# A change to a kernel

A Trainium2 kernel in raw Bass. Each change is traced through the code before it is run; then its result is given, and at the end why.

## The inputs

From the reference program:

~~~python
D_MODEL = 1024
BATCH = 1
SEQ = 256
DEPTH = 1
MEM_LEN = 256
D_MIX = D_MODEL
D_RWKV = D_MIX // 2
D_CONV = D_MIX - D_RWKV
RWKV_HEAD = 64
RWKV_HEADS = D_RWKV // RWKV_HEAD
CONV_WIDTH = 31
DECAY_LORA = 64
AAA_LORA = 64
MV_LORA = 32
GATE_LORA = 128
XA_HEADS = 4
XA_HEAD_DIM = D_MODEL // XA_HEADS
D_FF = -(-8 * D_MODEL // (3 * 256)) * 256
RMS_EPS = 1e-6
LN_EPS = 1e-5
GN_EPS = 64e-5
DECAY_SCALE = math.exp(-0.5)
N_RWKV_COLS = 3 * D_RWKV + DECAY_LORA + AAA_LORA + GATE_LORA
N_IN_FIRST = 2 * D_CONV + N_RWKV_COLS
N_IN_REST = N_IN_FIRST + MV_LORA
DEPTH_2 = 2
N_MIXERS = 2
N_A_LAYERS = (DEPTH_2 + N_MIXERS - 1) // N_MIXERS
N_B_LAYERS = DEPTH_2 // N_MIXERS
ATTN_HEAD_DIM = 128
ATTN_HEADS = D_MODEL // ATTN_HEAD_DIM
MOBA_BLOCK = 256
MOBA_TOPK = 3
Q_CHUNK = 128
ROPE_THETA = 10000.0
SSM_EXPAND = 2
SSM_D_INNER = SSM_EXPAND * D_MODEL
SSM_HEAD_DIM = 64
SSM_HEADS = SSM_D_INNER // SSM_HEAD_DIM
SSM_GROUPS = 8
SSM_HEADS_PER_GROUP = SSM_HEADS // SSM_GROUPS
def setup_inputs(seed=0):
    out = dict(first_inputs(seed))
    for name, value in second_inputs(seed + 1).items():
        if name != "x":
            out[name + "_2"] = value
    return out
def setup_inputs(seed=0):
    import zlib
    import numpy as np
    out = dict(_drawn_inputs(seed))
    spreads = {}
    factors = {'conv_ln_b': 3.551,
     'k_k': 7.281,
     'lnx_b': 4.956,
     'ffn1_norm_2': 3.38,
     'ffn2_norm_2': 3.835,
     'attn_q_norm_2': 8.0,
     'attn_k_norm_2': 8.0,
     'ssm_conv_b_2': 4.496,
     'ssm_norm_2': 8.103}
    for name, (base, spread) in spreads.items():
        noise = np.random.default_rng([zlib.crc32(name.encode()), seed]).standard_normal(out[name].shape)
        drawn = base * np.exp(spread * noise) if base else spread * noise
        out[name] = __import__('jax').numpy.asarray(drawn.astype(out[name].dtype))
    for name, factor in factors.items():
        out[name] = (out[name] * factor).astype(out[name].dtype)
    return out
~~~

## The kernel

This version passes the check below. Parts that the changes do not touch are left out, as marked.

~~~python
import math
from collections import namedtuple
from contextlib import ExitStack
import concourse.bass as bass
from concourse import mybir
F32 = mybir.dt.float32
F32R = mybir.dt.float32r
I32 = mybir.dt.int32
ALU = mybir.AluOpType
ACT = mybir.ActivationFunctionType
AX = mybir.AxisListType
P = 128
T = 256
TT = T // P
D = 1024
KC = D // P
FF = 2816
NB = FF // 256
# ... lines 19 to 23 left out
H = 4
# ... lines 25 to 29 left out
FIRST = {}
_n = 0
for _name, _count in STREAM:
    FIRST[_name] = _n
# ... lines 34 to 51 left out
def build_program(nc, W, cols, rows, post_gains, consts, x_in, mem_in, pos_in, out):
    with ExitStack() as ctx:
# ... lines 54 to 58 left out
        w_hi = sb("w_hi", H * 1024, F32R)[:].rearrange("p (h n) -> p h n", n=1024)
        w_lo = sb("w_lo", H * 1024, F32R)[:].rearrange("p (h n) -> p h n", n=1024)
        h_hi = sb("h_hi", KC * T, F32R)[:].rearrange("p (c t) -> p c t", c=KC)
        h_lo = sb("h_lo", KC * T, F32R)[:].rearrange("p (c t) -> p c t", c=KC)
        g_hi = sb("g_hi", 1024, F32R)[:].rearrange("p (q j t) -> p q j t", q=2, j=2)
        g_lo = sb("g_lo", 1024, F32R)[:].rearrange("p (q j t) -> p q j t", q=2, j=2)
        X = sb("x_resid", TT * D)[:].rearrange("p (t d) -> p t d", t=TT)
        xn_t = sb("x_normed", TT * D)
        xn = xn_t[:].rearrange("p (t d) -> p t d", t=TT)
        sg_t = sb("silu_gate", 1024)
        sg = sg_t[:].rearrange("p (q n) -> p q n", q=2)
        post_gain = sb("post_gain", D)
# ... lines 71 to 81 left out
        PS = ctx.enter_context(nc.psum_tensor("PS", [P, 8, 512], F32))
# ... lines 83 to 93 left out
        used_small = [0]
        def sm(n):
            used_small[0] += n
# ... lines 97 to 103 stand in the diff
            return arena[:, at:at + words]
        o = 0
        pin_r = region(o, 3598); o += 3598
# ... lines 107 to 169 left out
        posf, trig, turns = sm(TT), sm(256), sm(256)
        nmax, psum_, rsum = sm(8), sm(8), sm(8)
        qkms, qkstd, qkr = sm(32), sm(32), sm(32)
        dta_r, dt_, dte, aexp = sm(64), sm(64), sm(64), sm(32)
        dta = dta_r.rearrange("p (t h) -> p t h", t=TT)
        nacs, dec0, eacs = sm(64), sm(32), sm(32)
        cvar, cstd, crstd, bst, bag = sm(2), sm(2), sm(2), sm(12), sm(4)
        ymean, ynvar, ynstd, ynrstd = sm(16), sm(16), sm(16), sm(16)
        ysms, ysstd, ysr = sm(16), sm(16), sm(16)
        NAMES = ("half_done hi_ready lo_ready hT_hi g_mult g_hi_ready yf_ready yf_hi o_hi o_ready ysT_hi "
                 "conv1_ready rounded_ready warm_ready x_part y_first g_dx dsplit_hi gain_loaded gain_read "
                 "params_loaded x_loaded mem_loaded pos_loaded out_stored dve_step ssq_ready ms_ready "
                 "std_ready xn_ready xT_ready hT_ready silu_ready act_ready yssq_ready yms_ready ystd_ready "
                 "pad_ready pin_ready glu_ready q_mixed lora_ready wa_done g_done decay_ready a_ready g_ready "
                 "kmT_ready vm_ready kkraw_ready kksq_ready kksum_done kkmax_ready bonus_in bonus_sum_done "
                 "ab_ready tok_done tok_ready gram_done gram_ready invq_done invq_ready invx_done inv_ready "
# ... lines 186 to 192 stand in the diff
                 "g_yev ys_sq ys_ms ys_std ysn_ready ysT_done ysT_ready").split()
        S = namedtuple("Signals", NAMES)(*[sem(n) for n in NAMES])
        loaded = [sem(f"loaded{r}") for r in range(R)]
        def done(eng, name, slot, i=0):
            eng.wait_ge(S.half_done, LOOP * i + 2 * (FIRST[name] + slot) + 2)
        def ffn_half(f, kind, b):
            at = {"G": 3 * b - 1 if b else 0, "U": 3 * b if b else 1, "D": 3 * b + 4 if b < NB - 1 else 32}[kind]
            return 2 * (FIRST[f"ffn{f}"] + at)
# ... lines 201 to 203 left out
        def _(pool):
            tt = nc.gpsimd.tensor_tensor
            c16 = lambda ap: ap.rearrange("p (s t) -> p s t", s=16)
            for k in range(3):
                if k:
                    pool.wait_ge(S.gain_read, k)
                else:
                    pool.wait_ge(S.pin_ready, 1)
                pool.dma_start(post_gain[:], post_gains[k:k + 1, :].broadcast_to([P, D])).then_inc(S.gain_loaded, 16)
                if k == 0:
                    for n in range(7):
# ... lines 215 to 220 left out
                        tt(tshift.rearrange("p (c t) -> p c t", c=2), pin[:, n % 4, :, 0:T], pin[:, n % 4, :, 1:T + 1],
                            ALU.subtract).then_inc(S.diff_ready, 1)
                    pool.wait_ge(S.bonus_in, 1)
                    pool.wait_ge(S.scan_done, 1)
# ... lines 225 to 227 left out
                    pool.wait_ge(S.kk_used, 1)
# ... lines 229 to 236 left out
            for q, src in enumerate((q_r, k_r)):
                s4 = src.rearrange("p (t h d) -> p t h d", t=TT, h=8)
                w2 = rt2.rearrange("p (t h d) -> p t h d", t=TT, h=8)
                pool.wait_ge(S.qk_normed, q + 1)
# ... lines 241 to 246 left out
                last.then_inc(S.sin_ready, 1)
            pool.wait_ge(S.rows_loaded, 16)
# ... lines 249 to 257 left out
            for n in range(2 * G):
                g, t = n // 2, n % 2
                b = n % 2
                gs = slice(g * 256, (g + 1) * 256)
# ... lines 262 to 273 left out
                if n >= 2:
                    gate(n - 2)
            gate(2 * G - 2)
# ... lines 277 to 283 stand in the diff
                sp.dma_start(raw[:, 2 * n:2 * n + 2, :], W3[n]).then_inc(loaded[n], 16)
            with sp.Fori(1, NSLOTS // R) as i:
                for r in range(R):
                    sp.wait_ge(S.lo_ready, i * (2 * R) + (2 * r + 2 - 2 * R))
                    sp.dma_start(raw[:, 2 * r:2 * r + 2, :], W3[i * R + r]).then_inc(loaded[r], 16)
# ... lines 289 to 310 stand in the diff
                return mm(out, lhs[1], rhs[0], start=False, stop=stop)
            def feat_half(n, bank, j, i=0, normed=None):
                pe.wait_ge(S.lo_ready, LOOP * i + n + 1)
                for c in range(KC):
                    if normed is not None and c % 2 == 0:
                        pe.wait_ge(S.hT_ready, 8 * normed + c + 2)
                    cs = slice(c * P, (c + 1) * P)
                    last = products(PS[:, bank, j * T:(j + 1) * T], (w_hi[:, n % H, cs], w_lo[:, n % H, cs]),
                                    (h_hi[:, c, :], h_lo[:, c, :]), c == 0, c == KC - 1)
                last.then_inc(S.half_done, 1)
# ... lines 321 to 327 stand in the diff
                    for h in range(2):
# ... lines 329 to 343 stand in the diff
                    if b >= 2:
                        pe.wait_ge(S.act_ready, ii * 2 + (NB * f + b - 1))
                    feat_slot(ffn_half(f, "G", b), 4 + 2 * (b % 2), i, None if b else k)
# ... lines 347 to 355 stand in the diff
                with pe.Fori(0, (NB - 3) // 2) as i:
                    for b in (1, 2):
                        gate_up(b + 1, i, i)
                        down(b, i, i)
                gate_up(NB - 1)
                down(NB - 2)
                down(NB - 1)
            def attention(a, src_q, src_k, src_v, dtiles, first, causal):
                for h in range(4):
                    for t in range(TT):
                        keys = P if causal and t == 0 else T
                        out_ = PS[:, h, t * T:t * T + keys]
                        if causal:
                            mm(PS[:, h, t * T + t * P:t * T + (t + 1) * P], future_r, ident_r, start=True, stop=False)
                            parts = [slice(t * P, (t + 1) * P)] + ([slice(0, P)] if t else [])
                        else:
                            parts = [slice(0, T)]
# ... lines 373 to 406 left out
            pe.wait_ge(S.consts_loaded, 16)
# ... lines 408 to 484 left out
            for g in range(NCK):
# ... lines 486 to 515 left out
                for c in range(4):
# ... lines 517 to 519 left out
                    for h in (2 * c, 2 * c + 1):
                        hs = slice(h * 64, (h + 1) * 64)
                        mm(PS[cp:cp + 64, 2, hs], RKT[cp:cp + 64, hs], V_t[cp:cp + 64, t, hs], start=g == 0,
                           stop=False)
                        last = mm(PS[cp:cp + 64, 2, hs], RBT[cp:cp + 64, hs], U[cp:cp + 64, hs], start=False,
# ... lines 525 to 537 left out
                    last = nc.tensor.transpose(PS[:, 6 + c // 2, at:at + P], tmp[:, t * 512 + c * P:t * 512 + (c + 1) * P],
                                               ident)
            last.then_inc(S.cnT_done, 1)
# ... lines 541 to 547 stand in the diff
                for t in range(TT):
                    at = c % 2 * T + t * P
# ... lines 550 to 556 stand in the diff
                    pe.wait_ge(S.hT_ready, 16)
                if n >= 2:
                    pe.wait_ge(S.kmT_ready, n - 1)
                feat_slot(2 * (FIRST["km"] + n), 4 + n % 2)
            pe.wait_ge(S.x_part, 4)
            rows_matrix("vm", 0)
            pe.wait_ge(S.kmT_ready, 4)
            norm(2)
            pe.wait_ge(S.vm_ready, 4)
            for n in range(4):
                feat_slot(2 * (FIRST["wq"] + n), n, 0, None if n else 2)
# ... lines 568 to 570 left out
            rows_matrix("wo", 4, last_of_x=True)
            norm(3)
# ... lines 573 to 606 left out
            for t in range(TT):
                for c in range(KC):
                    ts = slice(t * P, (t + 1) * P)
# ... lines 610 to 622 left out
            for n in range(16):
                bank = [4, 5, 6, 7][n % 4]
# ... lines 625 to 628 left out
            for n in range(10):
# ... lines 630 to 633 left out
                for q in range(4):
                    if n < 8:
                        src = xsT[:, n % 4 * 4 + q, n // 4 * P:(n // 4 + 1) * P]
                    else:
                        src = bcT[:, (n - 8) * 4 + q, 0:P]
# ... lines 639 to 688 left out
                last.then_inc(S.ysT_done, 1)
            for n in range(4):
# ... lines 691 to 700 stand in the diff
            ffn(4)
        @block.scalar
        def _(act):
            A = nc.scalar.activation
            cursor = [0]
            def split(last, i=0):
                while cursor[0] <= min(last, 2 * NSLOTS - 1):
                    n = cursor[0]
                    if n % 2 == 0:
                        act.wait_ge(loaded[n // 2 % R], i * (16 * LOOP // 2 // R) + 16 * (n // 2 // R + 1))
                    if n >= H:
                        act.wait_ge(S.half_done, LOOP * i + n - H + 1)
                    A(w_hi[:, n % H, :], raw[:, n % (2 * R), :], ACT.Copy).then_inc(S.hi_ready, 1)
                    cursor[0] += 1
            def when_done(name, slot):
                split(2 * (FIRST[name] + slot) + 4)
                done(act, name, slot)
# ... lines 718 to 751 stand in the diff
                    split(n + 4, i)
                    act.wait_ge(S.half_done, LOOP * i + n + 2)
                    if b >= 2:
                        act.wait_ge(S.act_ready, ii * 2 + (NB * f + b - 1))
                    A(sg[:, b % 2, :], PS[:, 4 + 2 * (b % 2), :], ACT.Silu).then_inc(S.silu_ready, 1)
                    split(n + 7, i)
                    act.wait_ge(S.g_mult, ii * 2 + (NB * f + b + 1))
                    A(g_hi[:, b % 2, :, :].rearrange("p j t -> p (j t)"), sg[:, b % 2, :], ACT.Copy)\
# ... lines 760 to 762 left out
                with act.Fori(0, (NB - 3) // 2) as i:
                    for b in (2, 3):
                        silu(b, i, i)
                cursor[0] += LOOP * ((NB - 3) // 2 - 1)
# ... lines 767 to 773 stand in the diff
                    for t in range(TT):
                        keys, s = (P if causal and t == 0 else T), 2 * h + t
                        last = A(prob[:, s, 0:keys], PS[:, h, t * T:t * T + keys], ACT.Exp, bias=nmax[:, s:s + 1],
                                 scale=scale, accum_out=psum_[:, s:s + 1])
                    last.then_inc(S.exp_ready, 1)
                for h in range(4):
# ... lines 780 to 784 left out
                    parts = [(0, 0), (1, P)] if causal else [(0, 0), (1, 0)]
                    for m, t0 in parts:
                        last = A(probT[:, h - 1, m, t0:T], PS[:, 3 + h, m * T + t0:(m + 1) * T], ACT.Copy)
                    last.then_inc(S.probT_ready, 1)
            act.dma_start(ctab[:], consts).then_inc(S.consts_loaded, 16)
            act.dma_start(ptab[:], cols).then_inc(S.params_loaded, 16)
            act.dma_start(rtab[:], rows.broadcast_to([P, NR_])).then_inc(S.rows_loaded, 16)
# ... lines 792 to 798 stand in the diff
            to_h(0)
            split(3)
            act.wait_ge(S.pad_ready, 1)
            for n in range(11):
                when_done("w_in", n)
# ... lines 804 to 808 left out
                elif n < 9:
# ... lines 810 to 816 left out
                if n == 2:
# ... lines 818 to 822 left out
                    for c in range(4):
                        A(decay[:, c * T:(c + 1) * T], PS[:, 4 + c // 2, c % 2 * T:(c % 2 + 1) * T], ACT.Sigmoid,
                          bias=pc("w0", c))
                    for c in range(4):
                        last = A(a_f[:, c * T:(c + 1) * T], PS[:, 6 + c // 2, c % 2 * T:(c % 2 + 1) * T], ACT.Sigmoid,
                                 bias=pc("a0", c))
                    last.then_inc(S.a_ready, 1)
                    act.wait_ge(S.a_ready, 1)
                    A(invP, decay, ACT.Exp, scale=DECAY).then_inc(S.decay_ready, 1)
                    act.wait_ge(S.decay_ready, 1)
                    A(decay, decay, ACT.Exp, scale=-DECAY).then_inc(S.decay_ready, 1)
# ... lines 834 to 836 left out
                if n == 5:
                    act.wait_ge(S.kkmax_ready, 1)
                    A(tmp, tmp, ACT.Sqrt).then_inc(S.kk_std, 1)
            split(25)
            act.wait_ge(S.tok_done, 1)
            for i, (bank, dst, t) in enumerate(((0, V_t, 0), (1, V_t, 1), (2, K_t, 0), (3, K_t, 1),
                                                (6, B_t, 0), (7, B_t, 1))):
                if i % 2 == 0:
                    A(dst[:, t, :], PS[:, bank, :], ACT.Copy).then_inc(S.tok_ready, 1)
# ... lines 846 to 860 left out
            A(cstd, cvar, ACT.Sqrt).then_inc(S.cstd_ready, 1)
            act.wait_ge(S.cnT_done, 1)
            for c in range(4):
                A(YF[:, c, :], PS[:, 6 + c // 2, c % 2 * T:(c % 2 + 1) * T], ACT.Silu, bias=pc("ln_b", c),
                  scale=pc("ln_g", c)).then_inc(S.convY_ready, 1)
            act.wait_ge(S.convY_ready, 4)
            A(h_hi[:, 0:4, :], YF[:, 0:4, :], ACT.Copy).then_inc(S.yf_hi, 1)
            act.wait_ge(S.ynvar_ready, 1)
            A(ynstd, ynvar, ACT.Sqrt).then_inc(S.ynstd_ready, 1)
            split(2 * FIRST["w_out"] + 5)
            for n in range(2):
                cs = slice(4 + 2 * n, 6 + 2 * n)
                act.wait_ge(S.yT_ready, n + 1)
                A(h_hi[:, cs, :], YF[:, cs, :], ACT.Copy).then_inc(S.yf_hi, 1)
            split(2 * FIRST["w_out"] + 7)
            act.wait_ge(S.mem_loaded, 16)
# ... lines 877 to 885 stand in the diff
                    .then_inc(S.kmT_ready, 1)
                if n == 0:
                    stats(2, X, 1)
            when_done("vm", 3)
            for b in range(4):
                A(vm[:, b // 2, b % 2 * 512:(b % 2 + 1) * 512], PS[:, b, :], ACT.Copy).then_inc(S.vm_ready, 1)
            to_h(2)
            for n in range(4):
                when_done("wq", n)
# ... lines 895 to 897 left out
            def outputs(a, first, banks):
                for n in range(banks):
                    act.wait_ge(S.o_done, [0, 4, 6][a] + n + 1)
                    A(h_hi[:, first + 2 * n:first + 2 * n + 2, :], PS[:, n, :].rearrange("p (c t) -> p c t", c=2),
# ... lines 902 to 915 stand in the diff
                    A(dst[:, b * 512:(b + 1) * 512], PS[:, bank + b, :], ACT.Copy).then_inc(S.qk_evac, 1)
                act.wait_ge(S.qk_evac, 4 * (q + 1))
                A(rt1, dst, ACT.Square).then_inc(S.qk_sq, 1)
                act.wait_ge(S.qk_ms, q + 1)
                A(qkstd[:, q * 16:(q + 1) * 16], qkms[:, q * 16:(q + 1) * 16], ACT.Sqrt).then_inc(S.qk_std, 1)
            when_done("v", 3)
            for b in range(4):
                A(v2[:, b // 2, b % 2 * 512:(b % 2 + 1) * 512], PS[:, b, :], ACT.Copy).then_inc(S.v_ready, 1)
            split(2 * FIRST["attn_o"] + 3)
            for q, dst in enumerate((qT, kT2)):
                act.wait_ge(S.qkT_done, q + 1)
                for n in range(4):
                    A(dst[:, 2 * n:2 * n + 2, :], PS[:, 4 + n, :].rearrange("p (c t) -> p c t", c=2), ACT.Copy)\
                        .then_inc(S.qkT_ready, 1)
            for half in range(2):
# ... lines 931 to 942 stand in the diff
            A(aexp, row("a_log"), ACT.Exp).then_inc(S.aneg, 1)
            act.wait_ge(S.dt_exp, 1)
            A(dte, dte, ACT.Ln, bias=1.0).then_inc(S.dt_ln, 1)
            for half in range(2):
                when_done("z", 4 * half + 3)
# ... lines 948 to 950 left out
            def conv_silu(c):
                act.wait_ge(S.conv4_ready, c + 1)
                dst = (xsT if c < 16 else bcT)[:, c % 16, :]
                A(dst, ctmp[:, c // 2 % 4, c % 2 * T:(c % 2 + 1) * T], ACT.Silu).then_inc(S.xbc_ready, 1)
            for n in range(16):
                when_done("xbc", n)
                if n >= 4:
                    act.wait_ge(S.xbc_ready, 2 * n - 6)
                for j in range(2):
                    c = 2 * n + j
                    A(ctmp[:, n % 4, j * T:(j + 1) * T], PS[:, 4 + n % 4, j * T:(j + 1) * T], ACT.Identity,
                      bias=pc("sconv_b", c), scale=pc("sconv_w", 3 * 32 + c)).then_inc(S.conv1_ready, 1)
# ... lines 963 to 969 left out
            A(eacs, nacs[:, 32:64], ACT.Exp, scale=-1.0).then_inc(S.decay2_done, 1)
            for n in range(10):
                act.wait_ge(S.sT_done, n + 1)
                if n < 8:
                    dst = xtok[:, n // 4, n % 4 * 512:(n % 4 + 1) * 512]
                else:
                    dst = Btok[:, (n - 8) * 4:(n - 7) * 4, :].rearrange("p g n -> p (g n)")
                A(dst, PS[:, n % 4, :], ACT.Copy).then_inc(S.sT_ready, 1)
# ... lines 978 to 984 left out
            for n in range(2 * G):
# ... lines 986 to 989 left out
                for r in range(4):
                    h = 4 * g + r
                    last = A(LT[:, b, r, :], PS[:, b, r * P:(r + 1) * P], ACT.Exp,
                             bias=nacs[:, t * 32 + h:t * 32 + h + 1])
# ... lines 994 to 1005 left out
            A(ysstd, ysms, ACT.Sqrt).then_inc(S.ys_std, 1)
            split(2 * FIRST["ssm_out"] + 3)
            for c in range(16):
                act.wait_ge(S.ysT_done, c // 2 + 1)
                if c >= KC:
                    split(2 * FIRST["ssm_out"] + c - KC + 4)
                    act.wait_ge(S.half_done, 2 * FIRST["ssm_out"] + c - KC + 1)
# ... lines 1013 to 1020 stand in the diff
            v = nc.vector
            steps = [0]
            def step(ins):
                steps[0] += 1
                ins.then_inc(S.dve_step, 1)
                dve.wait_ge(S.dve_step, steps[0])
            cursor = [0]
            def split(last, i=0):
                while cursor[0] <= min(last, 2 * NSLOTS - 1):
                    n = cursor[0]
                    dve.wait_ge(S.hi_ready, LOOP * i + n + 1)
                    v.tensor_tensor(w_lo[:, n % H, :], raw[:, n % (2 * R), :], w_hi[:, n % H, :].bitcast(F32),
                                    ALU.subtract).then_inc(S.lo_ready, 1)
                    cursor[0] += 1
            def when_done(name, slot):
# ... lines 1036 to 1050 stand in the diff
                    v.scalar_tensor_tensor(h_lo[:, c, :], PS[:, 4 + c // 2, c % 2 * T:(c % 2 + 1) * T],
                                           pc("gain", 8 * k + c), h_hi[:, c, :].bitcast(F32), ALU.mult, ALU.subtract)\
# ... lines 1053 to 1095 stand in the diff
                    split(n + 6, i)
                    dve.wait_ge(S.half_done, LOOP * i + n + 4)
                    dve.wait_ge(S.silu_ready, ii * 2 + (NB * f + b + 1))
                    v.tensor_tensor(sg[:, b % 2, :], sg[:, b % 2, :], PS[:, 5 + 2 * (b % 2), :], ALU.mult)\
                        .then_inc(S.g_mult, 1)
                    split(n + 7, i)
                    dve.wait_ge(S.g_hi_ready, ii * 2 + (NB * f + b + 1))
                    v.tensor_tensor(g_lo[:, b % 2, :, :].rearrange("p j t -> p (j t)"), sg[:, b % 2, :],
                                    g_hi[:, b % 2, :, :].rearrange("p j t -> p (j t)").bitcast(F32),
# ... lines 1105 to 1107 left out
                with dve.Fori(0, (NB - 3) // 2) as i:
                    for b in (2, 3):
                        hidden(b, i, i)
                cursor[0] += LOOP * ((NB - 3) // 2 - 1)
                hidden(NB - 1)
            def attention(a, scale, causal):
# ... lines 1114 to 1140 left out
                normed(1)
                maxima(3)
                odd(1)
# ... lines 1144 to 1149 stand in the diff
            dve.wait_ge(S.params_loaded, 16)
            to_h(0)
            split(3)
# ... lines 1153 to 1156 left out
            def shift(n):
                split(2 * n + 4)
                dve.wait_ge(S.diff_ready, 1 + n)
                c = [12, 4, 6, 0, 2, 8, 10][n]
                for j in range(2):
                    last = v.scalar_tensor_tensor(Q[:, c + j, :], tshift[:, j * T:(j + 1) * T], pc("mu", c + j),
                                                  pin[:, n % 4, j, 1:T + 1], ALU.mult, ALU.add)
# ... lines 1164 to 1189 left out
            last.then_inc(S.scan_done, 1)
# ... lines 1191 to 1194 left out
            dve.wait_ge(S.scan_done, 1)
            step(v.scalar_tensor_tensor(c16(newton), Pinc, -1.0, c16(invP), ALU.mult, ALU.mult))
            v.scalar_tensor_tensor(invP, newton, 2.0, invP, ALU.add, ALU.mult).then_inc(S.invP_ready, 1)
# ... lines 1198 to 1203 left out
            dve.wait_ge(S.kk_std, 1)
# ... lines 1205 to 1207 left out
            v.scalar_tensor_tensor(a_f, kk, -1.0, a_f, ALU.mult, ALU.mult).then_inc(S.kk_used, 1)
            dve.wait_ge(S.kk_used, 1)
# ... lines 1210 to 1215 left out
            for i, (bank, dst, t) in enumerate(((0, V_t, 0), (1, V_t, 1), (2, K_t, 0), (3, K_t, 1),
                                                (6, B_t, 0), (7, B_t, 1))):
                if i % 2 == 1:
                    v.tensor_copy(dst[:, t, :], PS[:, bank, :]).then_inc(S.tok_ready, 1)
# ... lines 1220 to 1297 left out
            def head_stats(t):
                ts, sq = slice(8 * t, 8 * t + 8), sqr[:, t * 512:(t + 1) * 512].rearrange("p (h d) -> p h d", h=8)
# ... lines 1300 to 1313 left out
            v.tensor_scalar(cvar, bag[:, 1:4:2], 1e-5, None, ALU.add).then_inc(S.cvar_ready, 1)
# ... lines 1315 to 1319 left out
            def yf_low(n):
                cs = [slice(0, 4), slice(4, 6), slice(6, 8)][n]
                dve.wait_ge(S.yf_hi, n + 1)
                v.tensor_tensor(h_lo[:, cs, :], YF[:, cs, :], h_hi[:, cs, :].bitcast(F32), ALU.subtract)\
                    .then_inc(S.yf_ready, 1)
            head_stats(1)
            v.tensor_scalar(ynvar, ynvar, 1.0 / 64, 64e-5, ALU.mult, ALU.add).then_inc(S.ynvar_ready, 1)
            yf_low(0)
            dve.wait_ge(S.ynstd_ready, 1)
            step(v.reciprocal(ynrstd, ynstd))
            for t in range(TT):
                v.tensor_tensor(y8(t), y8(t), b8h(ynrstd, t), ALU.mult).then_inc(S.yn_ready, 1)
            split(2 * FIRST["w_out"] + 5)
            for n in range(2):
                dve.wait_ge(S.ynT_done, n + 1)
                for c in (2 * n, 2 * n + 1):
                    last = v.scalar_tensor_tensor(YF[:, 4 + c, :], PS[:, 4 + n, c % 2 * T:(c % 2 + 1) * T], pc("lnx_g", c),
                                                  bonus[:, c * T:(c + 1) * T], ALU.mult, ALU.add)
                step(last)
                yt = YF[:, 4 + 2 * n:6 + 2 * n, :].rearrange("p c t -> p (c t)")
                v.tensor_tensor(yt, yt, g_f[:, n * 512:(n + 1) * 512], ALU.mult).then_inc(S.yT_ready, 1)
                dve.wait_ge(S.yT_ready, n + 1)
            yf_low(1)
# ... lines 1343 to 1351 stand in the diff
            to_h(2)
            when_done("wq", 3)
            def outputs(a, first, banks):
                for n in range(banks):
                    dve.wait_ge(S.o_hi, [0, 4, 6][a] + n + 1)
                    cs = slice(first + 2 * n, first + 2 * n + 2)
                    v.tensor_tensor(h_lo[:, cs, :], PS[:, n, :].rearrange("p (c t) -> p c t", c=2),
# ... lines 1359 to 1371 stand in the diff
            norm(5, ("ffn1", 32))
            hd = lambda ap: ap.rearrange("p (s d) -> p s d", s=16)
            for q in range(2):
                when_done("qk"[q], 3)
                dve.wait_ge(S.qk_sq, q + 1)
                qs = slice(q * 16, (q + 1) * 16)
                step(v.tensor_reduce(qkms[:, qs], hd(rt1), AX.X, ALU.add))
                v.tensor_scalar(qkms[:, qs], qkms[:, qs], 1.0 / 128, 1e-6, ALU.mult, ALU.add).then_inc(S.qk_ms, 1)
            for q, (src, gain) in enumerate(((q_r, "q_gain"), (k_r, "k_gain"))):
                split(2 * FIRST["v"] + 3 + q)
                dve.wait_ge(S.qk_std, q + 1)
                qs = slice(q * 16, (q + 1) * 16)
                step(v.reciprocal(qkr[:, qs], qkstd[:, qs]))
                step(v.tensor_tensor(hd(src), hd(src), qkr[:, qs].unsqueeze(2).broadcast_to([P, 16, 128]), ALU.mult))
                v.tensor_tensor(hd(src), hd(src), row(gain).unsqueeze(1).broadcast_to([P, 16, 128]), ALU.mult)\
                    .then_inc(S.qk_normed, 1)
                dve.wait_ge(S.qk_normed, q + 1)
# ... lines 1389 to 1396 left out
                dve.wait_ge(S.sin_ready, q + 1)
                hs_ = lambda ap, a: hd(ap)[:, :, a:a + 64]
                v.tensor_tensor(hs_(src, 0), hs_(rt1, 0), hs_(rt2, 0), ALU.subtract)
                v.tensor_tensor(hs_(src, 64), hs_(rt1, 64), hs_(rt2, 64), ALU.add).then_inc(S.qk_roped, 1)
# ... lines 1401 to 1428 left out
            v.tensor_tensor(dec0, nacs[:, 0:32], PS[:, 6, 64:96], ALU.add).then_inc(S.acs_ready, 1)
            for c in range(32):
# ... lines 1431 to 1434 left out
                dst = ctmp[:, c // 2 % 4, c % 2 * T:(c % 2 + 1) * T]
# ... lines 1436 to 1438 left out
                v.scalar_tensor_tensor(dst[:, 3:T], ps[:, 0:T - 3], pc("sconv_w", c), dst[:, 3:T], ALU.mult,
                                       ALU.add).then_inc(S.conv4_ready, 1)
# ... lines 1441 to 1471 left out
            v.tensor_scalar(ysms, ysms, 1.0 / 256, 1e-6, ALU.mult, ALU.add).then_inc(S.ys_ms, 1)
# ... lines 1473 to 1512 left out
def kernel(**inputs):
# ... lines 1514 to 1533 left out
    def ffn2(which, i):
        return ffn(a[f"ffn{which}_w_gate_2"][i], a[f"ffn{which}_w_up_2"][i], a[f"ffn{which}_w_down_2"][i])
    parts = {"w_in": feat(w_in), "km": feat(wkv[:, :D]), "vm": rows(wkv[:, D:]), "w_out": rows(a["w_out"][0]),
# ... lines 1537 to 1570 left out
~~~

## The check

Each version is built for the chip and then run in the instruction-level simulator with its race detector on. The run must end, and the outputs must be finite and agree with the reference within bounds. A version can fail by a data race, a semaphore race, a deadlock, NaN or inf, wrong values, a read of memory that it has not written, or a refusal by the build. The simulator fills memory that was never written with NaN and refuses most reads of bytes that still belong to an earlier tile. The race detector takes semaphore waits and drains, with what follows from them, as order. Queue order serves between TensorE's matmuls and transposes, except in the row-tile case below; on another engine it does not order a compute instruction's write after an earlier compute instruction's read, whatever the distance. It also counts as data races, when nothing orders them, two engines on one PSUM bank and 32-partition quadrant, reads included; two matmuls from different row tiles of one tiling mode into one bank and quadrant; and two Pool instructions in which different Q7 cores both read or both write the same 16 partitions, the cores being counted from each operand's start partition. A wait on an engine's compute instruction covers its earlier compute instructions. Most reads of SBUF or PSUM bytes last written under another tensor's name are refused, padding included.

## Change 1, to the kernel above

~~~diff
--- before.py
+++ after.py
@@ -97,7 +97,7 @@
             assert used_small[0] <= 1400
             return small[:, used_small[0] - n:used_small[0]]
         ssq, ms, std, rstd = sm(4), sm(2), sm(2), sm(2)
-        warm = sm(1)
+        warm, eps = sm(1), sm(1)
         yssq, yms, ystd, yrstd = sm(4), sm(2), sm(2), sm(2)
         def region(at, words):
             assert at + words <= ARENA, (at, words)
@@ -186,7 +186,7 @@
                  "ru_done ru_ready u_done u_ready z_done z_ready yc_done yc_ready ynvar_ready ynstd_ready "
                  "yn_ready ynT_done yT_ready conv_ready convT_done cvar_ready cstd_ready cn_ready cnT_done "
                  "convY_ready score_done nmax_ready exp_ready prob_ready probT_done probT_ready o_done qT_ready "
-                 "consts_loaded sin_ready qk_normed kk_std rows_loaded diff_ready kk_used scan_done "
+                 "ssq_own yssq_own y_half consts_loaded sin_ready qk_normed kk_std rows_loaded diff_ready kk_used scan_done "
                  "invP_ready rk_ready g_sum qk_evac qk_sq qk_ms qk_std qk_roped qkT_done qkT_ready v_ready "
                  "ang_ready trig_ready dt_done dt_abs dt_exp dt_ln aneg dta_ready acs_done acs_ready decay2_done "
                  "conv4_ready xbc_ready z_ready2 sT_done sT_ready g_cb g_lt g_w g_y g_st g_stready g_xdt g_xdec "
@@ -277,7 +277,8 @@
             gate(2 * G - 1)
         @block.sync
         def _(sp):
-            sp.dma_start(X, x_in.rearrange("(t p) d -> p t d", p=P)).then_inc(S.x_loaded, 16)
+            for t in range(TT):
+                sp.dma_start(X[:, t, :], x_in[t * P:(t + 1) * P, :]).then_inc(S.x_loaded, 16)
             for n in range(R):
                 if n == 1:
                     sp.wait_ge(S.params_loaded, 16)
@@ -289,22 +290,24 @@
             for n in range(NSLOTS // R * R, NSLOTS):
                 sp.wait_ge(S.lo_ready, 2 * (n - R) + 2)
                 sp.dma_start(raw[:, 2 * (n % R):2 * (n % R) + 2, :], W3[n]).then_inc(loaded[n % R], 16)
-            sp.wait_ge(S.x_part, 36)
-            sp.dma_start(out.rearrange("(t p) d -> p t d", p=P), X).then_inc(S.out_stored, 16)
-            sp.wait_ge(S.out_stored, 16)
+            for t in range(TT):
+                sp.wait_ge(S.x_part, 34 + 2 * t)
+                sp.dma_start(out[t * P:(t + 1) * P, :], X[:, t, :]).then_inc(S.out_stored, 16)
+            sp.wait_ge(S.out_stored, 32)
         @block.tensor
         def _(pe):
             mm = nc.tensor.matmul
             def norm(k, src=xn):
-                pe.wait_ge(S.xn_ready, 4 * k + 2)
-                for c in range(KC):
-                    if c == 2:
-                        pe.wait_ge(S.xn_ready, 4 * k + 4)
-                    for t in range(TT):
+                for t in range(TT):
+                    for c in range(KC):
+                        if t == 0 and c == 0:
+                            pe.wait_ge(S.xn_ready, 3 * k + 1)
+                        if t and c in (0, 2):
+                            pe.wait_ge(S.xn_ready, 3 * k + 2 + c // 2)
                         at = c % 2 * 256 + t * P
                         last = nc.tensor.transpose(PS[:, 4 + c // 2, at:at + P], src[:, t, c * P:(c + 1) * P], ident)
-                    if c % 2:
-                        last.then_inc(S.xT_ready, 1)
+                        if t and c % 2:
+                            last.then_inc(S.xT_ready, 1)
             def products(out, lhs, rhs, start, stop):
                 mm(out, lhs[0], rhs[0], start=start, stop=False)
                 mm(out, lhs[0], rhs[1], start=False, stop=False)
@@ -321,7 +324,7 @@
             def feat_slot(n, bank, i=0, normed=None):
                 feat_half(n, bank, 0, i, normed)
                 feat_half(n + 1, bank, 1, i)
-            def rows_half(n, hi, lo, bank, start, stop, i=0, last_of_x=False):
+            def rows_half(n, hi, lo, bank, start, stop, i=0):
                 pe.wait_ge(S.lo_ready, LOOP * i + n + 1)
                 for t in range(TT):
                     ts = slice(t * P, (t + 1) * P)
@@ -329,15 +332,32 @@
                         hs = slice(h * 512, (h + 1) * 512)
                         last = products(PS[:, bank + 2 * t + h, :], (hi[:, ts], lo[:, ts]),
                                         (w_hi[:, n % H, hs], w_lo[:, n % H, hs]), start, stop)
-                    if last_of_x and t == 0:
+                last.then_inc(S.half_done, 1)
+            def rows_last(n, his, los, bank):
+                pe.wait_ge(S.lo_ready, n + 2)
+                for t, hs_ in ((0, (0, 1)), (1, (0,)), (1, (1,))):
+                    ts = slice(t * P, (t + 1) * P)
+                    for j in range(2):
+                        for h in hs_:
+                            hs = slice(h * 512, (h + 1) * 512)
+                            last = products(PS[:, bank + 2 * t + h, :], (his[j][:, ts], los[j][:, ts]),
+                                            (w_hi[:, (n + j) % H, hs], w_lo[:, (n + j) % H, hs]), False, j == 1)
+                        if t and hs_ == (1,):
+                            last.then_inc(S.half_done, 1)
+                    if t == 0:
                         last.then_inc(S.y_first, 1)
-                last.then_inc(S.half_done, 1)
+                    elif hs_ == (0,):
+                        last.then_inc(S.y_half, 1)
             def rows_matrix(name, bank, n=4, first=0, normed=None, last_of_x=False):
                 for j in range(2 * n):
                     if normed is not None:
                         pe.wait_ge(S.hT_ready, 8 * normed + j + 1)
+                    if last_of_x and j == 2 * n - 2:
+                        rows_last(2 * (FIRST[name] + first) + j, [h_hi[:, (j + q) % KC, :] for q in range(2)],
+                                  [h_lo[:, (j + q) % KC, :] for q in range(2)], bank)
+                        break
                     rows_half(2 * (FIRST[name] + first) + j, h_hi[:, j % KC, :], h_lo[:, j % KC, :], bank, j == 0,
-                              j == 2 * n - 1, 0, last_of_x and j == 2 * n - 1)
+                              j == 2 * n - 1)
             def ffn(f):
                 k = [3, 4, 6, 7, 9][f]
                 def gate_up(b, i=0, ii=0):
@@ -347,9 +367,13 @@
                     feat_slot(ffn_half(f, "U", b), 5 + 2 * (b % 2), i)
                 def down(b, i=0, ii=0):
                     pe.wait_ge(S.act_ready, ii * 2 + (NB * f + b + 1))
+                    if b == NB - 1:
+                        rows_last(ffn_half(f, "D", b), [g_hi[:, b % 2, j, :] for j in range(2)],
+                                  [g_lo[:, b % 2, j, :] for j in range(2)], 0)
+                        return
                     for j in range(2):
                         rows_half(ffn_half(f, "D", b) + j, g_hi[:, b % 2, j, :], g_lo[:, b % 2, j, :], 0,
-                                  b == 0 and j == 0, b == NB - 1 and j == 1, i, b == NB - 1 and j == 1)
+                                  b == 0 and j == 0, False, i)
                 gate_up(0)
                 gate_up(1)
                 down(0)
@@ -541,7 +565,7 @@
             def mixed_rows(js):
                 for j in js:
                     pe.wait_ge(S.yf_ready, [1, 1, 1, 1, 2, 2, 3, 3][j])
-                    rows_half(2 * FIRST["w_out"] + j, h_hi[:, j, :], h_lo[:, j, :], 0, j == 0, j == 7, 0, j == 7)
+                    rows_half(2 * FIRST["w_out"] + j, h_hi[:, j, :], h_lo[:, j, :], 0, j == 0, False)
             mixed_rows(range(4))
             pe.wait_ge(S.yn_ready, 2)
             for c in range(4):
@@ -550,7 +574,9 @@
                     last = nc.tensor.transpose(PS[:, 4 + c // 2, at:at + P], Y[:, t, c * P:(c + 1) * P], ident)
                 if c % 2:
                     last.then_inc(S.ynT_done, 1)
-            mixed_rows(range(4, 8))
+            mixed_rows(range(4, 6))
+            pe.wait_ge(S.yf_ready, 3)
+            rows_last(2 * FIRST["w_out"] + 6, [h_hi[:, j, :] for j in (6, 7)], [h_lo[:, j, :] for j in (6, 7)], 0)
             norm(1, MEM)
             for n in range(4):
                 if n == 0:
@@ -691,10 +717,13 @@
                 out_transposes(n)
             for n in range(8):
                 pe.wait_ge(S.ysT_ready, 2 * n + 2)
+                if n == 7:
+                    rows_last(2 * (FIRST["ssm_out"] + n), [h_hi[:, j, :] for j in (6, 7)],
+                              [h_lo[:, j, :] for j in (6, 7)], 4)
+                    break
                 for j in range(2):
                     c = (2 * n + j) % KC
-                    rows_half(2 * (FIRST["ssm_out"] + n) + j, h_hi[:, c, :], h_lo[:, c, :], 4, n == 0 and j == 0,
-                              n == 7 and j == 1, 0, n == 7 and j == 1)
+                    rows_half(2 * (FIRST["ssm_out"] + n) + j, h_hi[:, c, :], h_lo[:, c, :], 4, n == 0 and j == 0, False)
                 if n < 4:
                     out_transposes(n + 4)
             norm(9)
@@ -718,34 +747,47 @@
             def warm_sqrt():
                 A(warm, warm, ACT.Sqrt)
             def stats(k, src=X, parts=0):
-                for t in range(TT):
-                    for h in range(2):
-                        hs = slice(h * 512, (h + 1) * 512)
-                        if parts:
-                            act.wait_ge(S.x_part, 4 * (parts - 1) + 2 * t + h + 1)
-                        A(xn[:, t, hs], src[:, t, hs], ACT.Square, accum_out=ssq[:, 2 * t + h:2 * t + h + 1])\
-                            .then_inc(S.ssq_ready, 1)
+                if parts:
+                    act.wait_ge(S.x_part, 4 * (parts - 1) + 2)
+                elif k == 0:
+                    act.wait_ge(S.x_loaded, 16)
+                A(xn[:, 0, :], src[:, 0, :], ACT.Square, accum_out=ssq[:, 0:1]).then_inc(S.ssq_own, 1)
+                act.wait_ge(S.ssq_own, 2 * k + 1)
+                A(std[:, 0:1], ssq[:, 0:1], ACT.Sqrt, bias=eps, scale=1.0 / D).then_inc(S.std_ready, 1)
+                if parts:
+                    act.wait_ge(S.x_part, 4 * (parts - 1) + 3)
+                elif k == 0:
+                    act.wait_ge(S.x_loaded, 32)
+                A(xn[:, 1, 0:512], src[:, 1, 0:512], ACT.Square, accum_out=ssq[:, 1:2]).then_inc(S.ssq_ready, 1)
+                if parts:
+                    act.wait_ge(S.x_part, 4 * (parts - 1) + 4)
+                A(xn[:, 1, 512:1024], src[:, 1, 512:1024], ACT.Square, accum_out=ssq[:, 2:3]).then_inc(S.ssq_own, 1)
+                act.wait_ge(S.ssq_own, 2 * k + 2)
                 act.wait_ge(S.ms_ready, k + 1)
-                A(std, ms, ACT.Sqrt).then_inc(S.std_ready, 1)
+                A(std[:, 1:2], ssq[:, 2:3], ACT.Sqrt, bias=ms[:, 1:2], scale=1.0 / D).then_inc(S.std_ready, 1)
             def to_h(k):
                 for c in range(KC):
                     act.wait_ge(S.xT_ready, 4 * k + c // 2 + 1)
                     A(h_hi[:, c, :], PS[:, 4 + c // 2, c % 2 * T:(c % 2 + 1) * T], ACT.Copy, scale=pc("gain", 8 * k + c))\
                         .then_inc(S.hT_hi, 1)
-            def norm(k):
+            def norm(k, after=None):
                 stats(k, X, k - 1)
+                if after:
+                    split(2 * (FIRST[after[0]] + after[1]) + 4)
                 to_h(k)
             def ysquare(k, bank, name, slot):
-                for t in range(TT):
-                    if t:
-                        done(act, name, slot)
-                    else:
-                        act.wait_ge(S.y_first, k + 1)
-                    for h in range(2):
-                        A(xn[:, t, h * 512:(h + 1) * 512], PS[:, bank + 2 * t + h, :], ACT.Square,
-                          accum_out=yssq[:, 2 * t + h:2 * t + h + 1]).then_inc(S.yssq_ready, 1)
+                act.wait_ge(S.y_first, k + 1)
+                A(xn[:, 0, :], PS[:, bank:bank + 2, :].rearrange("p a b -> p (a b)"), ACT.Square, accum_out=yssq[:, 0:1])\
+                    .then_inc(S.yssq_ready, 1)
+                act.wait_ge(S.yssq_ready, 3 * k + 1)
+                A(ystd[:, 0:1], yssq[:, 0:1], ACT.Sqrt, bias=eps, scale=1.0 / D).then_inc(S.ystd_ready, 1)
+                act.wait_ge(S.y_half, k + 1)
+                A(xn[:, 1, 0:512], PS[:, bank + 2, :], ACT.Square, accum_out=yssq[:, 1:2]).then_inc(S.yssq_ready, 1)
+                done(act, name, slot)
+                A(xn[:, 1, 512:1024], PS[:, bank + 3, :], ACT.Square, accum_out=yssq[:, 2:3]).then_inc(S.yssq_ready, 1)
+                act.wait_ge(S.yssq_ready, 3 * k + 3)
                 act.wait_ge(S.yms_ready, k + 1)
-                A(ystd, yms, ACT.Sqrt).then_inc(S.ystd_ready, 1)
+                A(ystd[:, 1:2], yssq[:, 2:3], ACT.Sqrt, bias=yms[:, 1:2], scale=1.0 / D).then_inc(S.ystd_ready, 1)
             def ffn(f):
                 def silu(b, i=0, ii=0):
                     n = ffn_half(f, "G", b)
@@ -767,7 +809,7 @@
                 silu(NB - 1)
                 split(ffn_half(f, "D", NB - 1) + 1)
                 warm_sqrt()
-                split(ffn_half(f, "D", NB - 1) + 4)
+                split(ffn_half(f, "D", NB - 1) + 3)
             def attention(a, scale, causal):
                 def exps(h):
                     act.wait_ge(S.nmax_ready, 4 * a + h + 1)
@@ -792,7 +834,6 @@
             act.dma_start(pos_i[:], pos_in).then_inc(S.pos_loaded, 16)
             act.wait_ge(S.warm_ready, 1)
             warm_sqrt()
-            act.wait_ge(S.x_loaded, 16)
             stats(0)
             split(1)
             act.wait_ge(S.params_loaded, 16)
@@ -877,9 +918,10 @@
             act.wait_ge(S.yf_ready, 3)
             stats(1, MEM)
             warm_sqrt()
+            split(2 * (FIRST["w_out"] + 3) + 3)
+            ysquare(0, 0, "w_out", 3)
             split(2 * (FIRST["w_out"] + 3) + 4)
             to_h(1)
-            ysquare(0, 0, "w_out", 3)
             for n in range(4):
                 when_done("km", n)
                 A(kmT[:, 2 * n:2 * n + 2, :], PS[:, 4 + n % 2, :].rearrange("p (c t) -> p c t", c=2), ACT.Copy)\
@@ -902,14 +944,14 @@
                       ACT.Copy).then_inc(S.o_hi, 1)
             outputs(0, 0, 4)
             warm_sqrt()
-            split(2 * (FIRST["wo"] + 3) + 4)
+            split(2 * (FIRST["wo"] + 3) + 3)
             ysquare(1, 4, "wo", 3)
-            norm(3)
+            norm(3, ("wo", 3))
             ffn(0)
             ysquare(2, 0, "ffn0", 32)
-            norm(4)
+            norm(4, ("ffn0", 32))
             ffn(1)
-            norm(5)
+            norm(5, ("ffn1", 32))
             for q, (dst, bank) in enumerate(((q_r, 0), (k_r, 4))):
                 when_done("qk"[q], 3)
                 for b in range(4):
@@ -931,12 +973,12 @@
                 attention(1 + half, 128 ** -0.5, True)
                 outputs(1 + half, 4 * half, 2)
             warm_sqrt()
-            split(2 * FIRST["attn_o"] + 11)
-            norm(6)
+            split(2 * FIRST["attn_o"] + 9)
+            norm(6, ("attn_o", 3))
             ffn(2)
-            norm(7)
+            norm(7, ("ffn2", 32))
             ffn(3)
-            norm(8)
+            norm(8, ("ffn3", 32))
             act.wait_ge(S.dt_abs, 1)
             A(dte, dte, ACT.Exp, scale=-1.0).then_inc(S.dt_exp, 1)
             act.wait_ge(S.rows_loaded, 16)
@@ -1013,8 +1055,8 @@
                 A(h_hi[:, c % KC, :], PS[:, c // 2 % 4, c % 2 * T:(c % 2 + 1) * T], ACT.Copy,
                   scale=pc("ssm_norm", c)).then_inc(S.ysT_hi, 1)
             warm_sqrt()
-            split(2 * FIRST["ssm_out"] + 18)
-            norm(9)
+            split(2 * FIRST["ssm_out"] + 17)
+            norm(9, ("ssm_out", 7))
             ffn(4)
         @block.vector
         def _(dve):
@@ -1036,15 +1078,15 @@
                 split(2 * (FIRST[name] + slot) + 4)
                 done(dve, name, slot)
             def stats(k, src=X, dst=xn):
-                dve.wait_ge(S.ssq_ready, 4 * (k + 1))
-                step(v.tensor_tensor(ms, ssq[:, 0:4:2], ssq[:, 1:4:2], ALU.add))
-                v.tensor_scalar(ms, ms, 1.0 / D, 1e-6, ALU.mult, ALU.add).then_inc(S.ms_ready, 1)
-                dve.wait_ge(S.std_ready, k + 1)
-                step(v.reciprocal(rstd, std))
+                dve.wait_ge(S.std_ready, 2 * k + 1)
+                step(v.reciprocal(rstd[:, 0:1], std[:, 0:1]))
+                v.tensor_scalar(dst[:, 0, :], src[:, 0, :], rstd[:, 0:1], None, ALU.mult).then_inc(S.xn_ready, 1)
+                dve.wait_ge(S.ssq_ready, k + 1)
+                v.tensor_scalar(ms[:, 1:2], ssq[:, 1:2], 1.0 / D, 1e-6, ALU.mult, ALU.add).then_inc(S.ms_ready, 1)
+                dve.wait_ge(S.std_ready, 2 * k + 2)
+                step(v.reciprocal(rstd[:, 1:2], std[:, 1:2]))
                 for hs in (slice(0, 256), slice(256, 1024)):
-                    for t in range(TT):
-                        v.tensor_scalar(dst[:, t, hs], src[:, t, hs], rstd[:, t:t + 1], None, ALU.mult)\
-                            .then_inc(S.xn_ready, 1)
+                    v.tensor_scalar(dst[:, 1, hs], src[:, 1, hs], rstd[:, 1:2], None, ALU.mult).then_inc(S.xn_ready, 1)
             def to_h(k):
                 for c in range(KC):
                     dve.wait_ge(S.hT_hi, 8 * k + c // 2 * 2 + 2)
@@ -1053,43 +1095,45 @@
                         .then_inc(S.hT_ready, 1)
             def norm(k, after=None):
                 stats(k)
+                to_h(k)
                 if after:
                     split(2 * (FIRST[after[0]] + after[1]) + 4)
-                to_h(k)
             def ynorm(k, bank):
-                dve.wait_ge(S.yssq_ready, 4 * (k + 1))
-                step(v.tensor_tensor(yms, yssq[:, 0:4:2], yssq[:, 1:4:2], ALU.add))
-                v.tensor_scalar(yms, yms, 1.0 / D, 1e-6, ALU.mult, ALU.add).then_inc(S.yms_ready, 1)
-                dve.wait_ge(S.ystd_ready, k + 1)
-                step(v.reciprocal(yrstd, ystd))
+                h0, h1 = slice(0, 512), slice(512, 1024)
                 dve.wait_ge(S.gain_loaded, 16 * (k + 1))
-                parts = [(t, slice(h * 512, (h + 1) * 512), bank + 2 * t + h) for t in range(TT) for h in range(2)]
-                def scaled(t, hs, b):
-                    return v.scalar_tensor_tensor(xn[:, t, hs], PS[:, b, :], yrstd[:, t:t + 1], post_gain[:, hs],
-                                                  ALU.mult, ALU.mult)
-                step(scaled(*parts[0]))
-                for n, (t, hs, b) in enumerate(parts):
-                    if n < 3:
-                        nxt = scaled(*parts[n + 1])
-                        if n == 2:
-                            nxt.then_inc(S.gain_read, 1)
-                    v.tensor_tensor(X[:, t, hs], X[:, t, hs], xn[:, t, hs], ALU.add).then_inc(S.x_part, 1)
-                    dve.wait_ge(S.x_part, 4 * k + n + 1)
+                dve.wait_ge(S.yssq_ready, 3 * k + 1)
+                v.tensor_tensor(xn[:, 0, :], PS[:, bank:bank + 2, :].rearrange("p a b -> p (a b)"), post_gain[:], ALU.mult)
+                dve.wait_ge(S.ystd_ready, 2 * k + 1)
+                step(v.reciprocal(yrstd[:, 0:1], ystd[:, 0:1]))
+                v.scalar_tensor_tensor(X[:, 0, :], xn[:, 0, :], yrstd[:, 0:1], X[:, 0, :], ALU.mult, ALU.add)\
+                    .then_inc(S.x_part, 2)
+                dve.wait_ge(S.yssq_ready, 3 * k + 2)
+                v.tensor_scalar(yms[:, 1:2], yssq[:, 1:2], 1.0 / D, 1e-6, ALU.mult, ALU.add).then_inc(S.yms_ready, 1)
+                v.tensor_tensor(xn[:, 1, h0], PS[:, bank + 2, :], post_gain[:, h0], ALU.mult)
+                dve.wait_ge(S.yssq_ready, 3 * k + 3)
+                v.tensor_tensor(xn[:, 1, h1], PS[:, bank + 3, :], post_gain[:, h1], ALU.mult).then_inc(S.gain_read, 1)
+                dve.wait_ge(S.ystd_ready, 2 * k + 2)
+                step(v.reciprocal(yrstd[:, 1:2], ystd[:, 1:2]))
+                for hs in (h0, h1):
+                    v.scalar_tensor_tensor(X[:, 1, hs], xn[:, 1, hs], yrstd[:, 1:2], X[:, 1, hs], ALU.mult, ALU.add)\
+                        .then_inc(S.x_part, 1)
             residuals = [0]
             def residual(bank, factor, name, slot):
                 n = residuals[0]
                 residuals[0] += 1
                 first_of_n = [3, 4, 5, 6, 7, 8][n]
-                split(2 * (FIRST[name] + slot) + 2)
+                split(2 * (FIRST[name] + slot) + 3)
                 dve.wait_ge(S.y_first, first_of_n + 1)
-                for t in range(TT):
-                    if t:
+                v.scalar_tensor_tensor(X[:, 0, :], PS[:, bank:bank + 2, :].rearrange("p a b -> p (a b)"), factor, X[:, 0, :],
+                                       ALU.mult, ALU.add).then_inc(S.x_part, 2)
+                for h in range(2):
+                    if h:
                         done(dve, name, slot)
-                    for h in range(2):
-                        hs = slice(h * 512, (h + 1) * 512)
-                        v.scalar_tensor_tensor(X[:, t, hs], PS[:, bank + 2 * t + h, :], factor, X[:, t, hs],
-                                               ALU.mult, ALU.add).then_inc(S.x_part, 1)
-                split(2 * (FIRST[name] + slot) + 3)
+                    else:
+                        dve.wait_ge(S.y_half, first_of_n + 1)
+                    hs = slice(h * 512, (h + 1) * 512)
+                    v.scalar_tensor_tensor(X[:, 1, hs], PS[:, bank + 2 + h, :], factor, X[:, 1, hs],
+                                           ALU.mult, ALU.add).then_inc(S.x_part, 1)
             def ffn(f):
                 def hidden(b, i=0, ii=0):
                     n = ffn_half(f, "G", b)
@@ -1144,6 +1188,7 @@
                 normed(2)
                 normed(3)
                 odd(3)
+            v.memset(eps, 1e-6)
             v.memset(warm, 1.0).then_inc(S.warm_ready, 1)
             stats(0)
             split(1)
@@ -1343,9 +1388,9 @@
             yf_low(2)
             split(2 * FIRST["w_out"] + 7)
             stats(1, MEM, MEM)
-            when_done("w_out", 3)
+            split(2 * (FIRST["w_out"] + 3) + 3)
+            ynorm(0, 0)
             to_h(1)
-            ynorm(0, 0)
             when_done("km", 0)
             stats(2)
             when_done("vm", 3)
@@ -1359,13 +1404,13 @@
                                     h_hi[:, cs, :].bitcast(F32), ALU.subtract).then_inc(S.o_ready, 1)
             attention(0, 1.0 / 16, False)
             outputs(0, 0, 4)
-            when_done("wo", 3)
+            split(2 * (FIRST["wo"] + 3) + 3)
             ynorm(1, 4)
-            norm(3)
+            norm(3, ("wo", 3))
             ffn(0)
-            when_done("ffn0", 32)
+            split(2 * (FIRST["ffn0"] + 32) + 3)
             ynorm(2, 0)
-            norm(4)
+            norm(4, ("ffn0", 32))
             ffn(1)
             residual(0, 0.5, "ffn1", 32)
             dve.wait_ge(S.rows_loaded, 16)
~~~

### Trace

**Step 1, inventory of hunks.**
- Small words: new `eps`; used as an activation bias.
- Signals: new `ssq_own`, `yssq_own` (no printed use), `y_half`.
- SP in: the X load becomes two DMAs, both incrementing `x_loaded` by 16.
- SP out: two stores gated by `x_part` 34 and 36; final wait `out_stored` 32.
- PE `norm`: t outer, `xn_ready` counted 3 per norm, banks 4–7.
- PE `rows_last`: last two halves merged, order t0, t1h0, t1h1, with `y_first`, `y_half`, two `half_done`; callers in `rows_matrix`, `ffn`, w_out, ssm_out.
- ACT `stats`, `norm`, `ysquare`: per-t sums; `std_ready` 2 per norm, `ssq_ready` 1, `yssq_ready` 3, `ystd_ready` 2. Split points move from +4 to +3. The `x_loaded` wait moves into `stats`.
- DVE `stats`, `norm`, `ynorm`, `residual`: counterparts; `x_part` goes 2,1,1. New memset of `eps`; split points move.

**Step 2, `eps`.** Is it written before ACT reads it? DVE issues `v.memset(eps, 1e-6)` and then `v.memset(warm, 1.0).then_inc(S.warm_ready, 1)`. ACT does `act.wait_ge(S.warm_ready, 1)` before `stats(0)`. A wait on the later memset covers the earlier one. One word of growth; the total against 1400 cannot be formed from the printed lines.

**Step 3, X load.** SP runs `for t in range(TT): sp.dma_start(X[:, t, :], ...).then_inc(S.x_loaded, 16)`. t=0 and t=1 are issued back to back; no wait stands between them. ACT, in `stats(0)`, runs `act.wait_ge(S.x_loaded, 16)` and then squares `src[:, 0, :]`; later it waits for 32 before reading t=1.

Does 16 mean that the t=0 load has landed? The semaphore ends at 32. A value of 16 can come from DMA 0 whole, from DMA 1 whole, or from a mix of both. The Trainium skill's DMA page says that completion is not FIFO per issuing engine, and that two DMAs in flight sharing one semaphore can let a wait for the first pass on the second's engine increments, leaving stale data. It asks for one semaphore per in-flight slot.

Could another line order them? The later `if n == 1: sp.wait_ge(S.params_loaded, 16)` comes after both issues and concerns other DMAs. The old ACT line `act.wait_ge(S.x_loaded, 16)` belonged to a single DMA and is gone. Elsewhere the ring uses `loaded[n]` per slot, with reuse after `lo_ready`, and `gain_loaded` refills only after `gain_read`, so those increments are serialized. Nothing closes this one: different increments can meet the wait for 16, and it is the first read of X.

**Step 4, output stores.** `out_stored` also takes two DMAs, but its only wait is 32, which needs every increment. `x_part`: three `ynorm` plus six `residual` calls give 9×4 = 36; after eight, 32. The t=0 update adds 2, giving 34, and the last gives 36. The increments all come from DVE in order, and the first store reads X[:,0,:], which no later instruction writes.

**Step 5, `rows_last` counts.** Take w_out, n = 2F+6. `pe.wait_ge(S.lo_ready, n + 2)` needs halves n and n+1 split. DVE has `split(2 * (FIRST["w_out"] + 3) + 3)`, that is to n+3, whose ACT part waits for `half_done` n+3−4+1 = n. That is reached by the earlier halves, so no cycle. Inside, `if t and hs_ == (1,)` sits in the j loop, so j=0 and j=1 each increment `half_done`, total 2. j=0's weight slot is freed after its final read. The ACT split to +4 needs n+1 and stands after the statistics.

For ffn, ACT splits to D+3 and `residual` also to +3; attn_o +9 and ssm_out +17 equal last slot +3. The attn_o PE call is left out.

**Step 6, banks.** With bank = 0: after `y_first` PE writes only banks 2 and 3, while ACT squares 0–1. After `y_half` PE writes only bank 3, while ACT reads 2. DVE reads 0–1 after `yssq_ready` 3k+1, bank 2 after 3k+2 and bank 3 after 3k+3, each after ACT's read ended. `residual` waits `y_first`, `y_half` and `done` in the same pattern. For wo (bank 4) norm(3)'s transposes write banks 4–7; `xn_ready` comes from DVE after `ynorm`'s bank reads, so they are ordered.

**Step 7, `norm` on PE.** k=0: waits 1, 2, 3; k=1: 4, 5, 6; k=9: 28, 29, 30. DVE gives one increment for t=0 and two for t=1. `xT_ready` is raised at t=1, c odd: four per norm, and the next transposes write the next bank while ACT reads this one.

**Step 8, statistics handshakes.** k=0: ACT `ssq_own` 1, `std_ready` 1, `ssq_ready` 1, `ssq_own` 2; DVE raises `ms_ready` 1 after `ssq_ready` 1; ACT then raises `std_ready` 2. No cycle. Value: Sqrt(ssq2/D + ssq1/D + 1e-6) is the wanted row deviation. k=2 of `ysquare`: `yssq_ready` 7, 8, 9; `ystd_ready` 5, 6; `yms_ready` 3, with DVE waiting on the same numbers.

**Step 9, shared `xn`.** ACT dumps squares into xn[:,0,:] and DVE overwrites it after `yssq_ready` 3k+1; the t=1 halves follow 3k+2 and 3k+3. The `step(v.reciprocal(...))` wait covers the preceding products before they are read. The next `stats` overwrites xn[:,0,:] after `x_part` 4(parts−1)+2, and the t=1 halves after +3 and +4. `gain_read` sits on the last `post_gain` read.

**Step 10, legality.** The DVE forms have one PSUM input, and two-bank reads are contiguous fp32. `then_inc(S.x_part, 2)` departs from the skill's overview, which lists compute increments of 1; whether the builder refuses 2 is not stated there, so no verdict rests on it.

**Step 11, weighing.** The counters, banks and splits close. The open place is `x_loaded`: two unordered DMA increments and a wait at 16 for one of them. It is met in the first statistics of the kernel and holds on every schedule as an ambiguous wait, whichever DMA lands first. The unordered read of X[:,0,:] is its consequence. The forecast is a semaphore race on `x_loaded`.

Verdict before the run: it fails with a semaphore race (chance of passing: 10 in 100).

### Result

The version failed with a semaphore race.

~~~text
SemaphoreRace: Activation (I-8405) waits for semaphore $121 x_loaded >= 16, which can be met by SP (I-217) (incremented it to 16) and also by SP (I-218) (incremented it to 32): on hardware the wait may pass after either.
~~~

## Trying a fix

Step 3 found this: SP's I-217 and I-218 are the two X loads, either able to bring `x_loaded` to 16, where Activation I-8405 waits in `stats(0)`. Each load needs its own semaphore. The unused name `yssq_own` can give its place to the second one.

~~~diff
--- before.py
+++ after.py
@@ -187,5 +187,5 @@
                  "yn_ready ynT_done yT_ready conv_ready convT_done cvar_ready cstd_ready cn_ready cnT_done "
                  "convY_ready score_done nmax_ready exp_ready prob_ready probT_done probT_ready o_done qT_ready "
-                 "ssq_own yssq_own y_half consts_loaded sin_ready qk_normed kk_std rows_loaded diff_ready kk_used scan_done "
+                 "ssq_own x_late y_half consts_loaded sin_ready qk_normed kk_std rows_loaded diff_ready kk_used scan_done "
                  "invP_ready rk_ready g_sum qk_evac qk_sq qk_ms qk_std qk_roped qkT_done qkT_ready v_ready "
                  "ang_ready trig_ready dt_done dt_abs dt_exp dt_ln aneg dta_ready acs_done acs_ready decay2_done "
@@ -279,5 +279,5 @@
         def _(sp):
             for t in range(TT):
-                sp.dma_start(X[:, t, :], x_in[t * P:(t + 1) * P, :]).then_inc(S.x_loaded, 16)
+                sp.dma_start(X[:, t, :], x_in[t * P:(t + 1) * P, :]).then_inc((S.x_loaded, S.x_late)[t], 16)
             for n in range(R):
                 if n == 1:
@@ -758,5 +758,5 @@
                     act.wait_ge(S.x_part, 4 * (parts - 1) + 3)
                 elif k == 0:
-                    act.wait_ge(S.x_loaded, 32)
+                    act.wait_ge(S.x_late, 16)
                 A(xn[:, 1, 0:512], src[:, 1, 0:512], ACT.Square, accum_out=ssq[:, 1:2]).then_inc(S.ssq_ready, 1)
                 if parts:
~~~

Each wait for 16 now has one DMA behind it, so neither can be met by the other load. DVE reads X[:, 1, :] only after `std_ready` 2, which follows ACT's wait on `x_late`. The rename leaves the number of semaphores as it was, and `out_stored` is waited for only at its full 32. The risk is a left-out wait on `x_loaded`, or a second fault in the reordered statistics that the early stop hid; the recounted handshakes make that the smaller chance. Chance of passing: 82 in 100.

The patched version passed the check.

The run confirms that a semaphore per load removes the race; nothing later in the check then failed. The patched version was not run on a chip. The patch cures the fault and gives up nothing: both loads are still issued back to back, and the first half's statistics need only the first. The reuse of `yssq_own` rested on printed lines alone, and the build bears it out. `out_stored`, waited for only at 32, needs no mending.

## Why change 1 failed

The rule comes from the message and, for the chip, from the Trainium skill's page on DMA: two DMAs in flight on one semaphore can fill the count early, so a wait below the full total names neither. Before the change there was one load, so 16 meant all of X.

A chip could be harmed: that page reports stale reads observed on trn2 from this pattern. This kernel on a chip: not run.

The trace in hindsight. Step 3 decided it, and it holds.

Two side remarks are false.
- Step 1, "Split points move from +4 to +3": ACT's attn_o split goes from 2F+11 to 2F+9, which is slot 3's +5 to +3.
- Step 8, "`yms_ready` 3, with DVE waiting on the same numbers": DVE increments `yms_ready`; ACT waits for it.

Neither touches the forecast.

Step 10's doubt over `then_inc(S.x_part, 2)` is settled for build and simulator, since the patched version keeps it and passed. Step 2's space total and step 5's attn_o call rested on left-out lines; the patched version keeps both.

To carry over. When one DMA is split into several on the same semaphore, check every wait below the full total: unless something orders the DMAs, such a wait does not identify which one landed, so give each its own semaphore or wait for the full total.
